# A change to a kernel

A Trainium2 kernel in Tile. Each change is traced through the code before it is run; then its result is given, and at the end why.

## The inputs

From the reference program:

~~~python
D_MODEL = 2048
BATCH = 1
SEQ = 256
DEPTH = 1
GRID_W = 64
HEAD_DIM = 128
N_HEADS = D_MODEL // HEAD_DIM
N_HEADS_NA = N_HEADS // 4
N_HEADS_DIL = N_HEADS - N_HEADS_NA
W_NA = N_HEADS_NA * HEAD_DIM
W_DIL = N_HEADS_DIL * HEAD_DIM
NA_ROWS = 8
NA_COLS = 16
NA_QCOLS = 16
NA_KCOLS = NA_QCOLS + NA_COLS
DIL_PAIRS = ((128, 1), (512, 4), (2048, 16))
D_FF = 5632
PLE_DIM = 256
ROPE_THETA = 10000.0
EPS = 1e-6
NEG = -1e30
kernel_name = "hymba_style_na_dilated_macaron_encoder"
_drawn_inputs = setup_inputs
def setup_inputs(seed: int = 0) -> dict:
    key = jax.random.key(seed)
    ks = jax.random.split(key, 24)
    D = D_MODEL
    f32 = jnp.float32
    def nrm(k, shape, scale):
        return jax.random.normal(k, shape, f32) * scale
    def gain(k):
        return 1.0 + 0.05 * jax.random.normal(k, (DEPTH, D), f32)
    return {
        "x": nrm(ks[0], (BATCH, SEQ, D), 1.0),
        "p": nrm(ks[1], (DEPTH, BATCH, SEQ, PLE_DIM), 1.0),
        "ffn1_pre_g": gain(ks[2]),
        "ffn1_w_gate": nrm(ks[3], (DEPTH, D, D_FF), D ** -0.5),
        "ffn1_w_up": nrm(ks[4], (DEPTH, D, D_FF), D ** -0.5),
        "ffn1_w_down": nrm(ks[5], (DEPTH, D_FF, D), D_FF ** -0.5),
        "ffn1_post_g": gain(ks[6]),
        "mix_pre_g": gain(ks[7]),
        "w_qkv": nrm(ks[8], (DEPTH, D, 3 * D), D ** -0.5),
        "na_rpb": nrm(ks[9], (DEPTH, N_HEADS_NA, 2 * NA_ROWS - 1, 2 * NA_COLS - 1), 0.1),
        "out_g": gain(ks[10]),
        "w_o": nrm(ks[11], (DEPTH, D, D), D ** -0.5),
        "mix_post_g": gain(ks[12]),
        "ffn2_pre_g": gain(ks[13]),
        "ffn2_w_gate": nrm(ks[14], (DEPTH, D, D_FF), D ** -0.5),
        "ffn2_w_up": nrm(ks[15], (DEPTH, D, D_FF), D ** -0.5),
        "ffn2_w_down": nrm(ks[16], (DEPTH, D_FF, D), D_FF ** -0.5),
        "ffn2_post_g": gain(ks[17]),
        "ple_pre_g": gain(ks[18]),
        "w_ple_gate": nrm(ks[19], (DEPTH, D, D), D ** -0.5),
        "w_ple_proj": nrm(ks[20], (DEPTH, PLE_DIM, D), PLE_DIM ** -0.5),
        "ple_post_g": gain(ks[21]),
    }
def setup_inputs(seed=0):
    import zlib
    import numpy as np
    out = dict(_drawn_inputs(seed))
    spreads = {}
    factors = {'ffn2_pre_g': 2.84, 'ffn2_post_g': 4.12, 'ple_pre_g': 18.896, 'ple_post_g': 3.03}
    for name, (base, spread) in spreads.items():
        noise = np.random.default_rng([zlib.crc32(name.encode()), seed]).standard_normal(out[name].shape)
        drawn = base * np.exp(spread * noise) if base else spread * noise
        out[name] = __import__('jax').numpy.asarray(drawn.astype(out[name].dtype))
    for name, factor in factors.items():
        out[name] = (out[name] * factor).astype(out[name].dtype)
    return out
~~~

## The kernel

This version passes the check below.

~~~python
from contextlib import ExitStack
import concourse.bass as bass
import concourse.tile as tile
from concourse import mybir
from concourse.masks import make_identity
from concourse._compat import with_exitstack
F32 = mybir.dt.float32
F32R = mybir.dt.float32r
AF = mybir.ActivationFunctionType
ALU = mybir.AluOpType
AX = mybir.AxisListType
PSUM = bass.MemoryType.PSUM
P = 128
D = 2048
S = 256
NT = S // P
DFF = 5632
PLE = 256
HD = 128
GW = 64
NB = 512
KB = NB // P
EPS = 1e-6
FF_GROUPS = (4, 4, 3)
SUPER = 8
MID = 3
BIG = 3.0e38
@with_exitstack
def encoder_layer(ctx: ExitStack, tc: tile.TileContext, a: dict, out: bass.AP):
    nc = tc.nc
    const = ctx.enter_context(tc.tile_pool(name="const", bufs=1))
    resid = ctx.enter_context(tc.tile_pool(name="resid", bufs=1))
    acts = ctx.enter_context(tc.tile_pool(name="acts", bufs=1))
    wpool = ctx.enter_context(tc.tile_pool(name="wpool", bufs=3))
    gpool = ctx.enter_context(tc.tile_pool(name="gpool", bufs=3))
    work = ctx.enter_context(tc.tile_pool(name="work", bufs=2))
    small = ctx.enter_context(tc.tile_pool(name="small", bufs=4))
    ps_acc = ctx.enter_context(tc.tile_pool(name="ps_acc", bufs=4, space=PSUM))
    ps_tr = ctx.enter_context(tc.tile_pool(name="ps_tr", bufs=2, space=PSUM))
    ps_o = ctx.enter_context(tc.tile_pool(name="ps_o", bufs=2, space=PSUM))
    ident = const.tile([P, P], F32, name="ident")
    make_identity(nc, ident)
    mhalf = const.tile([P, 8], F32, name="mhalf")
    nc.gpsimd.memset(mhalf, -0.5)
    def load_pairs(w, r0, nk, c0, g, piece=4):
        pairs = []
        for k0 in range(0, nk, piece):
            n = min(piece, nk - k0)
            raw = wpool.tile([P, 4, NB], F32, name="raw", bufs=3)
            rows_ = w[r0 + k0 * P : r0 + (k0 + n) * P, c0 : c0 + NB]
            raw_loads.append(nc.sync.dma_start(raw[:, :n], rows_.rearrange("(k p) n -> p k n", p=P)))
            for j in range(0, n, 2):
                wh = wpool.tile([P, 2, NB], F32R, name="wh", bufs=6)
                wl = wpool.tile([P, 2, NB], F32R, name="wl", bufs=6)
                if g is None:
                    nc.scalar.copy(wh, raw[:, j : j + 2])
                    nc.vector.tensor_tensor(wl, raw[:, j : j + 2], wh.bitcast(F32), op=ALU.subtract)
                else:
                    for i in range(2):
                        k = r0 // P + k0 + j + i
                        nc.scalar.activation(wh[:, i], raw[:, j + i], AF.Copy, scale=g[:, k : k + 1])
                        nc.vector.scalar_tensor_tensor(
                            wl[:, i], raw[:, j + i], g[:, k : k + 1], wh[:, i].bitcast(F32),
                            op0=ALU.mult, op1=ALU.subtract,
                        )
                pairs.append((wh, wl))
        return pairs
    later, raw_loads = [], []
    def product(acc, lhs, w, r0, c0, g=None, first=True, last=True, step=SUPER, ahead=None, mid=None, jobs=True):
        nk = len(lhs)
        s0 = 0
        while s0 < nk:
            n = (nk - s0) % step or step
            if ahead is not None:
                ahead()
            pairs = load_pairs(w, r0 + s0 * P, n, c0, g)
            for t in range(NT):
                tok = slice(t * P, (t + 1) * P)
                for k in range(n):
                    if mid is not None and t == NT - 1 and s0 + n == nk and k == n - MID:
                        mid()
                    wh, wl = pairs[k // 2]
                    xh, xl = lhs[s0 + k]
                    lead = first and s0 + k == 0
                    tail = last and s0 + k == nk - 1
                    nc.tensor.matmul(acc[t], xh[:, tok], wh[:, k % 2], start=lead, stop=False)
                    nc.tensor.matmul(acc[t], xl[:, tok], wh[:, k % 2], start=False, stop=False)
                    nc.tensor.matmul(acc[t], xh[:, tok], wl[:, k % 2], start=False, stop=tail)
            s0 += n
            if jobs:
                for job in later:
                    job()
                later.clear()
    def accs(name):
        return [ps_acc.tile([P, NB], F32, name=f"{name}{t}", tag="acc") for t in range(NT)]
    def gain(g, c0, name):
        t = gpool.tile([P, NB], F32, name=name, tag="gain")
        nc.sync.dma_start(t, bass.AP(tensor=g.tensor, offset=g.offset + c0, ap=[[0, P], [1, NB]]))
        return t
    def rsqrt_mean(v, n, scale):
        m = small.tile([P, 1], F32, name="m")
        r = small.tile([P, 1], F32, name="r", bufs=16)
        c = scale * scale
        nc.vector.tensor_reduce(m, v, axis=AX.X, op=ALU.add)
        nc.vector.tensor_scalar(m, m, c / n, c * EPS, op0=ALU.mult, op1=ALU.add)
        nc.gpsimd.tensor_tensor(r, m, mhalf[:, :1], op=ALU.pow)
        return r
    def squares(x, acc_col):
        sq = work.tile([P, NB], F32, name="sq", tag="sq")
        nc.scalar.activation(sq, x, AF.Square, accum_out=acc_col)
    def transposed_split(x, hi, lo, t):
        tr = ps_tr.tile([P, KB, P], F32, name="tr", tag="tr")
        for k in range(KB):
            nc.tensor.transpose(tr[:, k], x[:, k * P : (k + 1) * P], ident)
        tok = slice(t * P, (t + 1) * P)
        nc.scalar.copy(hi[:, :, tok], tr)
        nc.vector.tensor_tensor(lo[:, :, tok], tr, hi[:, :, tok].bitcast(F32), op=ALU.subtract)
    def new_split(pool, name, bufs):
        hi = pool.tile([P, KB, S], F32R, name=f"{name}_h", tag=f"{name}_h", bufs=bufs)
        lo = pool.tile([P, KB, S], F32R, name=f"{name}_l", tag=f"{name}_l", bufs=bufs)
        return hi, lo
    def rows(blocks):
        return [(hi[:, k], lo[:, k]) for hi, lo in blocks for k in range(KB)]
    h = resid.tile([P, NT, D], F32, name="h")
    row_g = const.tile([P, 5, D // P], F32, name="row_g")
    nc.sync.dma_start(row_g, a["row_gT"].rearrange("p (i k) -> p i k", i=5))
    xT = a["xT"].rearrange("(k p) s -> p k s", p=P)
    x_blocks = [new_split(acts, "u", D // NB) for _ in range(D // NB)]
    x_load = iter(range(0, D // P, 2))
    def load_x():
        k = next(x_load)
        hi, lo = (u[:, k % KB : k % KB + 2] for u in x_blocks[k // KB])
        xb = work.tile([P, 2, S], F32, name="xb", tag="hg")
        nc.sync.dma_start(xb, xT[:, k : k + 2])
        nc.scalar.copy(hi, xb)
        nc.vector.tensor_tensor(lo, xb, hi.bitcast(F32), op=ALU.subtract)
    h_load = iter(range(NT))
    def load_h():
        t = next(h_load)
        with tc.issue_after(raw_loads[-1].ins):
            nc.sync.dma_start(h[:, t], a["x"][t * P : (t + 1) * P])
    def prenorm_factor(t):
        ss = small.tile([P, D // NB], F32, name="ssh")
        for b in range(D // NB):
            squares(h[:, t, b * NB : (b + 1) * NB], ss[:, b : b + 1])
        return rsqrt_mean(ss, D, 1.0)
    def residual(fg, ssf, scale, blocks, rs):
        blocks += [new_split(acts, "u", D // NB) for _ in range(D // NB)]
        r = []
        for b0 in range(0, D // NB, 2):
            for t in range(NT):
                if b0 == 0:
                    r.append(rsqrt_mean(ssf[t], D, scale))
                for b in range(b0, b0 + 2):
                    cols = slice(b * NB, (b + 1) * NB)
                    nc.vector.scalar_tensor_tensor(
                        h[:, t, cols], fg[:, t, cols], r[t], h[:, t, cols], op0=ALU.mult, op1=ALU.add
                    )
                    transposed_split(h[:, t, cols], *blocks[b], t)
                yield
        later.append(lambda: rs.extend(prenorm_factor(t) for t in range(NT)))
    def square_sums():
        return [small.tile([P, D // NB], F32, name="ssf") for _ in range(NT)]
    def swiglu(pool, f, ssf, res, blocks, rs, g_pre, w_gate, w_up, w_down, g_post):
        lhs = rows(blocks)
        f0 = 0
        for gi, ng in enumerate(FF_GROUPS):
            hid = []
            for nb in range(f0, f0 + ng):
                gate, up = accs("gate"), accs("up")
                gs = []
                def gate_out():
                    for t in range(NT):
                        s = pool.tile([P, NB], F32, name="sig")
                        nc.scalar.activation(s, gate[t], AF.Sigmoid, scale=rs[t])
                        y = pool.tile([P, NB], F32, name="gs", bufs=3)
                        nc.vector.scalar_tensor_tensor(
                            y, gate[t], rs[t], s, op0=ALU.mult, op1=ALU.mult
                        )
                        gs.append(y)
                if rs is None:
                    product(gate, lhs, w_gate, 0, nb * NB, g=g_pre, step=2, ahead=load_x)
                    product(up, lhs, w_up, 0, nb * NB, g=g_pre, ahead=load_h)
                    rs = [prenorm_factor(t) for t in range(NT)]
                    gate_out()
                else:
                    product(gate, lhs, w_gate, 0, nb * NB, g=g_pre)
                    gate_out()
                    product(up, lhs, w_up, 0, nb * NB, g=g_pre)
                split = new_split(pool, "hid", 4)
                for t in range(NT):
                    y = pool.tile([P, NB], F32, name="hm")
                    nc.vector.scalar_tensor_tensor(y, up[t], rs[t], gs[t], op0=ALU.mult, op1=ALU.mult)
                    later.append(lambda y=y, split=split, t=t: transposed_split(y, *split, t))
                hid.append(split)
            last = gi == len(FF_GROUPS) - 1
            hrows = rows(hid)
            for b in range(D // NB):
                gp = gain(g_post, b * NB, "g_post") if last else None
                acc = accs("down")
                def down_out(t):
                    f_t = f[:, t, b * NB : (b + 1) * NB]
                    if gi == 0:
                        nc.scalar.copy(f_t, acc[t])
                    else:
                        nc.vector.tensor_tensor(f_t, f_t, acc[t], op=ALU.add)
                    if last:
                        squares(f_t, ssf[t][:, b : b + 1])
                        nc.vector.tensor_tensor(f_t, f_t, gp, op=ALU.mult)
                def mid():
                    down_out(0)
                    if last and b == D // NB - 1:
                        next(res)
                product(acc, hrows, w_down, f0 * NB, b * NB, mid=mid)
                down_out(1)
            f0 += ng
    with tc.tile_pool(name="ffn1", bufs=2) as pool:
        f = pool.tile([P, NT, D], F32, name="f", bufs=1)
        ssf, u_blocks, u_rs = square_sums(), [], []
        res = residual(f, ssf, 2.0, u_blocks, u_rs)
        swiglu(
            pool, f, ssf, res, x_blocks, None, row_g[:, 0],
            a["ffn1_w_gate"], a["ffn1_w_up"], a["ffn1_w_down"], a["ffn1_post_g"],
        )
        list(res)
    rs = u_rs
    mix = ctx.enter_context(ExitStack())
    pool = mix.enter_context(tc.tile_pool(name="mix", bufs=1))
    with ExitStack() as att:
        mconst = att.enter_context(tc.tile_pool(name="mconst", bufs=1))
        attn = att.enter_context(tc.tile_pool(name="attn", bufs=1))
        dil_bias = mconst.tile([P, NT, S], F32, name="dil_bias")
        nc.sync.dma_start(dil_bias, a["dil_bias"].rearrange("(t p) k -> p t k", p=P))
        na_mask = attn.tile([P, NT, S], F32, name="na_mask", tag="y", bufs=2)
        nc.sync.dma_start(na_mask, a["na_mask"].rearrange("(t p) k -> p t k", p=P))
        na_bias = mconst.tile([P, NT, 4, S], F32, name="na_bias")
        flip = mconst.tile([P, P], F32, name="flip")
        nc.sync.dma_start(flip, a["flip"])
        rpb = a["rpb_pad"]
        n_h, n_dr, n_dc = rpb.shape
        for t in range(NT):
            for h0 in range(0, n_h, 2):
                raw = attn.tile([P, 2, S], F32, name="na_raw", tag="pr", bufs=2)
                for j in range(2):
                    for i in range(2):
                        r = 2 * t + i
                        src = bass.AP(
                            tensor=rpb.tensor,
                            offset=rpb.offset + ((h0 + j) * n_dr + 7 - r) * n_dc,
                            ap=[[1, GW], [n_dc, S // GW], [1, GW]],
                        )
                        nc.sync.dma_start(
                            raw[i * GW : (i + 1) * GW, j].rearrange("p (a c) -> p a c", c=GW), src
                        )
                tr = ps_tr.tile([P, 2, S], F32, name="tr", tag="tr")
                nc.tensor.matmul(tr, flip, raw, start=True, stop=True)
                for j in range(2):
                    nc.vector.tensor_tensor(na_bias[:, t, h0 + j], tr[:, j], na_mask[:, t], op=ALU.add)
        rope = mconst.tile([P, NT, 2, HD], F32, name="rope")
        nc.sync.dma_start(rope, a["rope"].rearrange("(t p) c d -> p t c d", p=P))
        lhs = rows(u_blocks)
        rq = []
        def query_factor():
            for t in range(NT):
                r = small.tile([P, 1], F32, name="rq", bufs=2)
                nc.vector.tensor_scalar(r, rs[t], HD**-0.5, 0.0, op0=ALU.mult, op1=ALU.add)
                rq.append(r)
        later.append(query_factor)
        def heads_transposed(acc, fac, rotate, name):
            xT_ = attn.tile([P, KB, S], F32, name=name)
            def turn(y, t):
                tr = ps_tr.tile([P, KB, P], F32, name="tr", tag="tr")
                for k in range(KB):
                    nc.tensor.transpose(tr[:, k], y[:, k].rearrange("p a d -> p (a d)"), ident)
                nc.scalar.copy(xT_[:, :, t * P : (t + 1) * P], tr)
            for t in range(NT):
                y = attn.tile([P, KB, 2, HD // 2], F32, name="y", tag="y", bufs=2)
                src = acc[t].rearrange("p (h a d) -> p h a d", a=2, d=HD // 2)
                if rotate:
                    z = work.tile([P, KB, 2, HD // 2], F32, name="z", tag="sq")
                    cos = rope[:, t, 0].unsqueeze(1).broadcast_to([P, KB, HD])
                    nsin = rope[:, t, 1, : HD // 2].unsqueeze(1).broadcast_to([P, KB, HD // 2])
                    sin = rope[:, t, 1, HD // 2 :].unsqueeze(1).broadcast_to([P, KB, HD // 2])
                    nc.vector.scalar_tensor_tensor(
                        y.rearrange("p h a d -> p h (a d)"), acc[t].rearrange("p (h d) -> p h d", d=HD),
                        fac[t], cos, op0=ALU.mult, op1=ALU.mult,
                    )
                    nc.vector.scalar_tensor_tensor(
                        z[:, :, 0], src[:, :, 1], fac[t], nsin, op0=ALU.mult, op1=ALU.mult
                    )
                    nc.vector.scalar_tensor_tensor(
                        z[:, :, 1], src[:, :, 0], fac[t], sin, op0=ALU.mult, op1=ALU.mult
                    )
                    nc.vector.tensor_tensor(y, y, z, op=ALU.add)
                else:
                    nc.scalar.activation(y, src, AF.Copy, scale=fac[t])
                later.append(lambda y=y, t=t: turn(y, t))
            return xT_
        def attend(qT, kT, v, bias, o_split):
            for t in range(NT):
                tok = slice(t * P, (t + 1) * P)
                o = ps_o.tile([P, KB, HD], F32, name="o")
                den = small.tile([P, KB], F32, name="den")
                for h0 in range(0, KB, 2):
                    sc = ps_tr.tile([P, 2, S], F32, name="sc", tag="tr")
                    pr = attn.tile([P, 2, S], F32, name="pr", bufs=2)
                    for j in range(2):
                        hh = h0 + j
                        nc.tensor.matmul(sc[:, j], qT[:, hh, tok], kT[:, hh], start=True, stop=True)
                    for j in range(2):
                        hh = h0 + j
                        sb = attn.tile([P, S], F32, name="sb", bufs=2)
                        nmax = small.tile([P, 1], F32, name="nmax")
                        nc.vector.tensor_tensor_reduce(
                            sb, sc[:, j], bias(t, hh), -1.0, BIG,
                            op0=ALU.add, op1=ALU.min, accum_out=nmax,
                        )
                        nc.scalar.activation(
                            pr[:, j], sb, AF.Exp, bias=nmax, scale=-1.0, accum_out=den[:, hh : hh + 1]
                        )
                    pt = ps_tr.tile([P, 2, NT, P], F32, name="pt", tag="tr")
                    for j in range(2):
                        for kt in range(NT):
                            nc.tensor.transpose(pt[:, j, kt], pr[:, j, kt * P : (kt + 1) * P], ident)
                    pts = attn.tile([P, 2, NT, P], F32, name="pts", bufs=2)
                    nc.scalar.copy(pts, pt)
                    for j in range(2):
                        hh = h0 + j
                        for kt in range(NT):
                            nc.tensor.matmul(
                                o[:, hh], pts[:, j, kt], v[:, kt, hh * HD : (hh + 1) * HD],
                                start=kt == 0, stop=kt == NT - 1,
                            )
                sq = work.tile([P, KB, HD], F32, name="sq", tag="sq")
                nc.scalar.activation(sq, o, AF.Square)
                ss = small.tile([P, KB], F32, name="sso")
                nc.vector.tensor_reduce(ss, sq, axis=AX.X, op=ALU.add)
                d2 = small.tile([P, KB], F32, name="d2")
                nc.vector.scalar_tensor_tensor(d2, den, HD * EPS, den, op0=ALU.mult, op1=ALU.mult)
                nc.vector.tensor_tensor(ss, ss, d2, op=ALU.add)
                nc.vector.tensor_scalar(ss, ss, 1.0 / HD, 0.0, op0=ALU.mult, op1=ALU.add)
                ro = small.tile([P, KB], F32, name="ro")
                nc.gpsimd.tensor_tensor(ro, ss, mhalf[:, :KB], op=ALU.pow)
                on = work.tile([P, KB, HD], F32, name="on", tag="hg")
                nc.vector.tensor_tensor(
                    on, o, ro.unsqueeze(2).broadcast_to([P, KB, HD]), op=ALU.mult
                )
                on = on.rearrange("p h d -> p (h d)")
                later.append(lambda on=on, t=t: transposed_split(on, *o_split, t))
        w_na, w_dil = 4 * HD, 12 * HD
        o_blocks = []
        for g in range(4):
            if g == 0:
                c = (0, w_na, 2 * w_na)
            else:
                c = tuple(3 * w_na + i * w_dil + (g - 1) * NB for i in range(3))
            acc = accs("q")
            product(acc, lhs, a["w_qkv"], 0, c[0], g=row_g[:, 1])
            qT = heads_transposed(acc, rq, g > 0, "qT")
            acc = accs("k")
            product(acc, lhs, a["w_qkv"], 0, c[1], g=row_g[:, 1])
            kT = heads_transposed(acc, rs, g > 0, "kT")
            acc = accs("v")
            product(acc, lhs, a["w_qkv"], 0, c[2], g=row_g[:, 1])
            v = attn.tile([P, NT, NB], F32, name="v")
            for t in range(NT):
                nc.scalar.activation(v[:, t], acc[t], AF.Copy, scale=rs[t])
            o_split = new_split(pool, "hid", 4)
            if g == 0:
                bias = lambda t, hh: na_bias[:, t, hh]
            else:
                bias = lambda t, hh: dil_bias[:, t]
            attend(qT, kT, v, bias, o_split)
            o_blocks.append(o_split)
    lhs = rows(o_blocks)
    pool2 = mix.enter_context(tc.tile_pool(name="mix_f", bufs=1))
    f = pool2.tile([P, NT, D], F32, name="f")
    ssf, u_blocks, rs = square_sums(), [], []
    res = residual(f, ssf, 1.0, u_blocks, rs)
    early = 12
    def mix_out(b, acc, t, gp):
        squares(acc[t], ssf[t][:, b : b + 1])
        nc.vector.tensor_tensor(f[:, t, b * NB : (b + 1) * NB], acc[t], gp, op=ALU.mult)
    started = []
    for b in range(2):
        acc = accs("mo")
        product(acc, lhs[:early], a["w_o"], 0, b * NB, g=row_g[:, 4], last=False, jobs=b > 0)
        started.append(acc)
    for b in range(D // NB):
        gp = gain(a["mix_post_g"], b * NB, "g_post")
        acc = started[b] if b < 2 else accs("mo")
        def mid():
            mix_out(b, acc, 0, gp)
            if b == D // NB - 1:
                next(res)
        k0 = early if b < 2 else 0
        product(acc, lhs[k0:], a["w_o"], k0 * P, b * NB, g=row_g[:, 4], first=k0 == 0, mid=mid)
        mix_out(b, acc, 1, gp)
    list(res)
    mix.close()
    ffn2 = ctx.enter_context(ExitStack())
    f_pool = ffn2.enter_context(tc.tile_pool(name="f2", bufs=1, side="right"))
    p_pool = ctx.enter_context(tc.tile_pool(name="p", bufs=1))
    p_h = p_pool.tile([P, PLE // P, S], F32R, name="p_h")
    p_l = p_pool.tile([P, PLE // P, S], F32R, name="p_l")
    with tc.tile_pool(name="ffn2", bufs=2) as pool:
        pT = pool.tile([P, PLE // P, S], F32, name="pT", tag="hm")
        nc.sync.dma_start(pT, a["pT"].rearrange("(k p) s -> p k s", p=P))
        nc.scalar.copy(p_h, pT)
        nc.vector.tensor_tensor(p_l, pT, p_h.bitcast(F32), op=ALU.subtract)
        f = f_pool.tile([P, NT, D], F32, name="f")
        ssf, ple_blocks, ple_rs = square_sums(), [], []
        res = residual(f, ssf, 2.0, ple_blocks, ple_rs)
        swiglu(
            pool, f, ssf, res, u_blocks, rs, row_g[:, 2],
            a["ffn2_w_gate"], a["ffn2_w_up"], a["ffn2_w_down"], a["ffn2_post_g"],
        )
    pool = ctx.enter_context(tc.tile_pool(name="ple", bufs=1))
    p_rows = [(p_h[:, k], p_l[:, k]) for k in range(PLE // P)]
    pp = []
    for b in range(D // NB):
        acc = accs("pp")
        product(acc, p_rows, a["w_ple_proj"], 0, b * NB)
        for t in range(NT):
            y = pool.tile([P, NB], F32, name="pp", bufs=NT * D // NB)
            nc.scalar.copy(y, acc[t])
            pp.append(y)
    list(res)
    ffn2.close()
    rs = ple_rs
    lhs = rows(ple_blocks)
    z = pool.tile([P, NT, D], F32, name="z")
    ssz = square_sums()
    for b in range(D // NB):
        cols = slice(b * NB, (b + 1) * NB)
        gp = gain(a["ple_post_g"], b * NB, "g_post")
        acc = accs("pg")
        product(acc, lhs, a["w_ple_gate"], 0, b * NB, g=row_g[:, 3])
        for t in range(NT):
            s = pool.tile([P, NB], F32, name="sig", bufs=2)
            nc.scalar.activation(s, acc[t], AF.Sigmoid, scale=rs[t])
            nc.vector.tensor_tensor(s, s, pp[b * NT + t], op=ALU.mult)
            squares(s, ssz[t][:, b : b + 1])
            nc.vector.tensor_tensor(z[:, t, cols], s, gp, op=ALU.mult)
    for t in range(NT):
        r = rsqrt_mean(ssz[t], D, 1.0)
        for b in range(D // NB):
            cols = slice(b * NB, (b + 1) * NB)
            nc.vector.scalar_tensor_tensor(
                z[:, t, cols], z[:, t, cols], r, h[:, t, cols], op0=ALU.mult, op1=ALU.add
            )
            nc.sync.dma_start(out[t * P : (t + 1) * P, cols], z[:, t, cols])
def _shape_constants():
    import numpy as np
    inv = np.float32(10000.0) ** (-np.arange(0, HD, 2, dtype=np.float32) / np.float32(HD))
    ang = np.arange(S, dtype=np.float32)[:, None] * inv.astype(np.float32)[None, :]
    cos, sin = np.cos(ang).astype(np.float32), np.sin(ang).astype(np.float32)
    rope = np.stack([cos, cos, -sin, sin], axis=1).reshape(S, 2, HD)
    i, j = np.arange(S)[:, None], np.arange(S)[None, :]
    count = np.zeros((S, S), np.int64)
    for window, dil in ((128, 1), (512, 4), (2048, 16)):
        reach = window // (2 * dil)
        count += ((i - j) % dil == 0) & (np.abs(i // dil - j // dil) <= reach)
    dil_bias = np.where(count > 0, np.log(np.maximum(count, 1)), -1e30).astype(np.float32)
    qc, kc = np.arange(S)[:, None] % GW, np.arange(S)[None, :] % GW
    q0 = np.clip(qc - 8, 0, GW - 16)
    na_mask = np.where((kc >= q0) & (kc < q0 + 16), 0.0, -1e30).astype(np.float32)
    p = np.arange(P)
    flip = (p[None, :] == (p // GW * GW + GW - 1 - p % GW)[:, None]).astype(np.float32)
    return {"rope": rope, "dil_bias": dil_bias, "na_mask": na_mask, "flip": flip}
_WEIGHTS = [
    "ffn1_w_gate", "ffn1_w_up", "ffn1_w_down", "w_qkv", "w_o",
    "ffn2_w_gate", "ffn2_w_up", "ffn2_w_down", "w_ple_gate", "w_ple_proj",
]
_ROW_GAINS = ["ffn1_pre_g", "mix_pre_g", "ffn2_pre_g", "ple_pre_g", "out_g"]
_GAINS = ["ffn1_post_g", "mix_post_g", "ffn2_post_g", "ple_post_g"]
def kernel(**inputs):
    import numpy as np
    import concourse.bacc as bacc
    from concourse.bass_utils import run_bass_kernel_spmd
    x = np.asarray(inputs["x"])[0]
    arrays = {
        "x": x,
        "xT": x.T,
        "pT": np.asarray(inputs["p"])[0, 0].T,
        "row_gT": np.concatenate(
            [np.asarray(inputs[n])[0].reshape(D // P, P).T for n in _ROW_GAINS], axis=1
        ),
        "rpb_pad": np.pad(np.asarray(inputs["na_rpb"])[0], ((0, 0), (0, 0), (48, 48))),
    }
    for name in _WEIGHTS + _GAINS:
        arrays[name] = np.asarray(inputs[name])[0]
    arrays.update(_shape_constants())
    arrays = {k: np.ascontiguousarray(v) for k, v in arrays.items()}
    nc = bacc.Bacc("TRN2", target_bir_lowering=False, num_devices=1)
    aps = {
        k: nc.dram_tensor(f"in_{k}", v.shape, mybir.dt.from_np(v.dtype), kind="ExternalInput").ap()
        for k, v in arrays.items()
    }
    out = nc.dram_tensor("out", (S, D), F32, kind="ExternalOutput").ap()
    with tile.TileContext(nc) as tc:
        encoder_layer(tc, aps, out)
    r = run_bass_kernel_spmd(nc, [{f"in_{k}": v for k, v in arrays.items()}], core_ids=[0])
    return r.results[0]["out"].reshape(1, S, D)
~~~

## The check

Each version is built for the chip and then run in the instruction-level simulator with its race detector on. The run must end, and the outputs must be finite and agree with the reference within bounds. A version can fail by a data race, a semaphore race, a deadlock, NaN or inf, wrong values, a read of memory that it has not written, or a refusal by the build. The simulator fills memory that was never written with NaN and refuses most reads of bytes that still belong to an earlier tile. Tile gives a tile its slot at its first write; tiles of one tag take their slots in the order in which the code first writes them, while other ready work may be reordered; a deadlock over slots is found when the kernel is built. The race detector takes semaphore waits and drains, with what follows from them, as order. Queue order serves between TensorE's matmuls and transposes, except in the row-tile case below; on another engine it does not order a compute instruction's write after an earlier compute instruction's read, whatever the distance. It also counts as data races, when nothing orders them, two engines on one PSUM bank and 32-partition quadrant, reads included; two matmuls from different row tiles of one tiling mode into one bank and quadrant; and two Pool instructions in which different Q7 cores both read or both write the same 16 partitions, the cores being counted from each operand's start partition. A wait on an engine's compute instruction covers its earlier compute instructions. Most reads of SBUF or PSUM bytes last written under another tensor's name are refused, padding included.

## Change 1, to the kernel above

~~~diff
--- before.py
+++ after.py
@@ -50,8 +50,8 @@
             rows_ = w[r0 + k0 * P : r0 + (k0 + n) * P, c0 : c0 + NB]
             raw_loads.append(nc.sync.dma_start(raw[:, :n], rows_.rearrange("(k p) n -> p k n", p=P)))
             for j in range(0, n, 2):
-                wh = wpool.tile([P, 2, NB], F32R, name="wh", bufs=6)
-                wl = wpool.tile([P, 2, NB], F32R, name="wl", bufs=6)
+                wh = wpool.tile([P, 2, NB], F32R, name="wh", bufs=7)
+                wl = wpool.tile([P, 2, NB], F32R, name="wl", bufs=7)
                 if g is None:
                     nc.scalar.copy(wh, raw[:, j : j + 2])
                     nc.vector.tensor_tensor(wl, raw[:, j : j + 2], wh.bitcast(F32), op=ALU.subtract)
@@ -66,13 +66,12 @@
                 pairs.append((wh, wl))
         return pairs
     later, raw_loads = [], []
-    def product(acc, lhs, w, r0, c0, g=None, first=True, last=True, step=SUPER, ahead=None, mid=None, jobs=True):
+    def product(acc, lhs, w, r0, c0, g=None, first=True, last=True, steps=None, ahead=None, mid=None, jobs=True):
         nk = len(lhs)
         s0 = 0
-        while s0 < nk:
-            n = (nk - s0) % step or step
+        for n in steps or [nk % SUPER] * (nk % SUPER > 0) + [SUPER] * (nk // SUPER):
             if ahead is not None:
-                ahead()
+                ahead(s0)
             pairs = load_pairs(w, r0 + s0 * P, n, c0, g)
             for t in range(NT):
                 tok = slice(t * P, (t + 1) * P)
@@ -126,17 +125,18 @@
     nc.sync.dma_start(row_g, a["row_gT"].rearrange("p (i k) -> p i k", i=5))
     xT = a["xT"].rearrange("(k p) s -> p k s", p=P)
     x_blocks = [new_split(acts, "u", D // NB) for _ in range(D // NB)]
-    x_load = iter(range(0, D // P, 2))
-    def load_x():
-        k = next(x_load)
+    def load_x(k):
+        if k % 2:
+            return
         hi, lo = (u[:, k % KB : k % KB + 2] for u in x_blocks[k // KB])
         xb = work.tile([P, 2, S], F32, name="xb", tag="hg")
         nc.sync.dma_start(xb, xT[:, k : k + 2])
         nc.scalar.copy(hi, xb)
         nc.vector.tensor_tensor(lo, xb, hi.bitcast(F32), op=ALU.subtract)
-    h_load = iter(range(NT))
-    def load_h():
-        t = next(h_load)
+    def load_h(k):
+        t = k // KB - NT
+        if t < 0:
+            return
         with tc.issue_after(raw_loads[-1].ins):
             nc.sync.dma_start(h[:, t], a["x"][t * P : (t + 1) * P])
     def prenorm_factor(t):
@@ -179,8 +179,8 @@
                         )
                         gs.append(y)
                 if rs is None:
-                    product(gate, lhs, w_gate, 0, nb * NB, g=g_pre, step=2, ahead=load_x)
-                    product(up, lhs, w_up, 0, nb * NB, g=g_pre, ahead=load_h)
+                    product(gate, lhs, w_gate, 0, nb * NB, g=g_pre, steps=[1, 1] + [2] * 7, ahead=load_x)
+                    product(up, lhs, w_up, 0, nb * NB, g=g_pre, steps=[4] * 4, ahead=load_h)
                     rs = [prenorm_factor(t) for t in range(NT)]
                     gate_out()
                 else:
@@ -233,7 +233,9 @@
         nc.sync.dma_start(dil_bias, a["dil_bias"].rearrange("(t p) k -> p t k", p=P))
         na_mask = attn.tile([P, NT, S], F32, name="na_mask", tag="y", bufs=2)
         nc.sync.dma_start(na_mask, a["na_mask"].rearrange("(t p) k -> p t k", p=P))
-        na_bias = mconst.tile([P, NT, 4, S], F32, name="na_bias")
+        na_bias = [
+            pool.tile([P, KB, S], F32, name="na_bias", tag=f"hid_{x}", bufs=4) for x in "hl"
+        ]
         flip = mconst.tile([P, P], F32, name="flip")
         nc.sync.dma_start(flip, a["flip"])
         rpb = a["rpb_pad"]
@@ -255,7 +257,7 @@
                 tr = ps_tr.tile([P, 2, S], F32, name="tr", tag="tr")
                 nc.tensor.matmul(tr, flip, raw, start=True, stop=True)
                 for j in range(2):
-                    nc.vector.tensor_tensor(na_bias[:, t, h0 + j], tr[:, j], na_mask[:, t], op=ALU.add)
+                    nc.vector.tensor_tensor(na_bias[t][:, h0 + j], tr[:, j], na_mask[:, t], op=ALU.add)
         rope = mconst.tile([P, NT, 2, HD], F32, name="rope")
         nc.sync.dma_start(rope, a["rope"].rearrange("(t p) c d -> p t c d", p=P))
         lhs = rows(u_blocks)
@@ -367,7 +369,7 @@
                 nc.scalar.activation(v[:, t], acc[t], AF.Copy, scale=rs[t])
             o_split = new_split(pool, "hid", 4)
             if g == 0:
-                bias = lambda t, hh: na_bias[:, t, hh]
+                bias = lambda t, hh: na_bias[t][:, hh]
             else:
                 bias = lambda t, hh: dil_bias[:, t]
             attend(qT, kT, v, bias, o_split)
@@ -400,9 +402,8 @@
     mix.close()
     ffn2 = ctx.enter_context(ExitStack())
     f_pool = ffn2.enter_context(tc.tile_pool(name="f2", bufs=1, side="right"))
-    p_pool = ctx.enter_context(tc.tile_pool(name="p", bufs=1))
-    p_h = p_pool.tile([P, PLE // P, S], F32R, name="p_h")
-    p_l = p_pool.tile([P, PLE // P, S], F32R, name="p_l")
+    p_h = work.tile([P, PLE // P, S], F32R, name="p_h", tag="hg")
+    p_l = work.tile([P, PLE // P, S], F32R, name="p_l", tag="hg")
     with tc.tile_pool(name="ffn2", bufs=2) as pool:
         pT = pool.tile([P, PLE // P, S], F32, name="pT", tag="hm")
         nc.sync.dma_start(pT, a["pT"].rearrange("(k p) s -> p k s", p=P))
~~~

### Trace

**Step 1. Hunks in order.**
- `wh`, `wl`: `bufs` 6 → 7, each slot [P, 2, 512] fp32 = 4 KiB.
- `product`: the `step` loop becomes a list `steps`, and `ahead()` becomes `ahead(s0)`.
- `load_x(k)`, `load_h(k)`: iterators replaced by arithmetic on the k-tile index. They touch `x_blocks`, tag `hg` and `h`.
- First `swiglu` block: gate uses `steps=[1, 1] + [2] * 7`, up uses `[4] * 4`.
- `na_bias`: one tile in `mconst` becomes two tiles in `mix`, tags `hid_h` and `hid_l`. The write and the lambda are re-indexed.
- `p_h`, `p_l`: moved from pool `p` to `work`, tag `hg`.

**Step 2. Default step list.** Does `[nk % SUPER] * (nk % SUPER > 0) + [SUPER] * (nk // SUPER)` match the old sizes?
- nk=16: old 16%8=0 → 8, then 8. New [8, 8].
- nk=12: old 4, then 8. New [4, 8].
- nk=4: [4]. nk=2: [2].

All agree, and `s0 += n` is still in the body. `mid` fires at `k == n - MID`, which is k=5 for n=8 and k=1 for n=4, inside the last chunk. The calls with custom lists pass no `mid`.

**Step 3. `load_x` indices.** With [1, 1, 2×7] the values of `s0` are 0, 1, 2, 4, ..., 14, and the sizes sum to 16.
- s0=0: loads k-tiles 0 and 1 into `x_blocks[0]`.
- s0=1: odd, so it returns. Tile 1 is already loaded.
- s0=2: loads tiles 2 and 3.
- s0=8: `x_blocks[2]`, tiles 0:2 of that block.
- s0=14: `x_blocks[3][:, 2:4]`.

Every lhs row is written before its matmul is traced.

**Step 4. `load_h` indices.** `s0` is 0, 4, 8, 12 and `t = k // KB - NT` gives -2, -1, 0, 1. Both halves of `h` are loaded, before `prenorm_factor` reads them. `raw_loads[-1]` exists, since the gate product has already appended to the list.

**Step 5. Chunks of one tile in `load_pairs`.** The gate product calls `load_pairs(w, 0, 1, c0, g)`. Which parts of `raw` are written and which are read?
- `for k0 in range(0, nk, piece)`: k0=0, n=min(4, 1)=1.
- The write is `nc.sync.dma_start(raw[:, :n], ...)`, which covers `raw[:, 0]` only: 512 fp32, or 2 KiB of the 8 KiB slot.
- `for j in range(0, n, 2)`: j=0 only.
- Here `g` is `row_g[:, 0]`, not None, so the branch runs `for i in range(2)`.
- i=0: reads `raw[:, 0]`, which is written.
- i=1: `nc.scalar.activation(wh[:, i], raw[:, j + i], AF.Copy, ...)` reads `raw[:, 1]`. The `scalar_tensor_tensor` into `wl[:, 1]` reads it too.

Does any other line write `raw[:, 1]` of this tile? The DMA is the only writer of `raw`, and `[:n]` stops at index 1. This is the very first `raw` tile of the kernel, so no earlier occupant of that slot exists either. `wpool` is open from the start, and only const, resid and acts tiles precede it, in their own pools. The bytes are therefore never written.

The second one-tile chunk (s0=1) takes the second `raw` slot and repeats the fault. Its gain index is k=1+i, so `g[:, 2:3]` is in range, but `raw[:, 1]` is again unwritten.

In the passing version every n is even (2, 4 or 8), so `raw[:, j + 1]` was always inside `[:n]`. The new list is what makes n odd.

**Step 6. Is the junk harmless downstream?** The matmul loop uses `for k in range(n)` with n=1, so only `wh[:, 0]` and `wl[:, 0]` reach TensorE. The NaN fill lands in `wh[:, 1]` and `wl[:, 1]` and is not multiplied. Output values would survive, but both the ScalarE and the VectorE instruction do read unwritten memory, and the check fails a version for that read itself.

**Step 7. `na_bias` slots.** Tag `hid_h` sees first writes in the order na_bias[0], o0, o1, o2, o3: five tiles over four slots. o3 needs the slot of na_bias[0], whose last read is in `attend` for g=0. o3's first write comes from the jobs queued after `attend` for g=3, so no cycle forms. Tag `hid_l` behaves the same with na_bias[1]. Each tile is 4×256×4 = 4 KiB, equal to the split tiles. Both `h0` values fill all four heads of `na_bias[t]`.

**Step 8. `p_h`, `p_l` in `hg`.** Two slots, each 2×256×4 = 2 KiB, the same as `xb` and `on`. The last `on` jobs drain in the first w_o product that has `jobs` true. No `hg` tile is requested after `p_h` and `p_l`, so holding both until the `pp` products blocks nothing.

**Step 9. Space, in bytes per partition.** Small tiles are counted at 32 bytes.
- Base: const 864, h 16384, u 32768, wpool 24576+57344=81920, gain 6144, work 8192, small 1600. Total 147872.
- ffn pools: 16384+4096+6144+32768+4096 = 63488, total 211360.
- Attention: mix 32768, mconst 4608, attn 26624, total 211872.

The Trainium skill's SBUF page gives about 208 KiB usable, 212992 bytes. Attention's total is the same as before the change (+8192 −8192), and the ffn total lies under it, so the allocation fits.

**Step 10. Forecast.** Build, slots and index arithmetic hold. The certain fault is the first weight chunk: `raw[:, :1]` is loaded and `raw[:, 1]` is read by the `AF.Copy` activation. It is met on every schedule at the start of the run. The simulator's NaN fill could make it surface as a NaN on the way, but the cause is a read of never-written memory, so that is the forecast.

Verdict before the run: it reads memory that it has not written, or goes out of bounds (chance of passing: 3 in 100).

### Result

The version read memory that it had not written, or went out of bounds.

~~~text
RuntimeError: Attempt to read data for sbuf tensor raw_117 (id: 22) accessed memory that's uninitialized
~~~

## Trying a fix

Step 5 found this fault: `raw_117` (id 22) is likely the `raw` tile of a one-tile chunk, of which only `raw[:, :1]` is loaded. The pair loop must stop at `n`; the `g is None` branch takes a fixed two as well, so both are bounded.

~~~diff
--- before.py
+++ after.py
@@ -53,9 +53,10 @@
                 wh = wpool.tile([P, 2, NB], F32R, name="wh", bufs=7)
                 wl = wpool.tile([P, 2, NB], F32R, name="wl", bufs=7)
+                m = min(2, n - j)
                 if g is None:
-                    nc.scalar.copy(wh, raw[:, j : j + 2])
-                    nc.vector.tensor_tensor(wl, raw[:, j : j + 2], wh.bitcast(F32), op=ALU.subtract)
+                    nc.scalar.copy(wh[:, :m], raw[:, j : j + m])
+                    nc.vector.tensor_tensor(wl[:, :m], raw[:, j : j + m], wh[:, :m].bitcast(F32), op=ALU.subtract)
                 else:
-                    for i in range(2):
+                    for i in range(m):
                         k = r0 // P + k0 + j + i
                         nc.scalar.activation(wh[:, i], raw[:, j + i], AF.Copy, scale=g[:, k : k + 1])
~~~

With `m` equal to 1 in the two one-tile chunks, only `raw[:, 0]` is read and only `wh[:, 0]` and `wl[:, 0]` are written, which is all the matmuls take. Elsewhere `m` is 2 as before. Tile counts and space do not change, and the build already succeeded. The remaining risk is a later fault hidden by this one, in the shared `hid_h`, `hid_l` or `hg` slots. Chance of passing: 91 in 100.

The patched version passed the check.

The run confirms the cure. `m` removes the read, adds no order and gives up no part of the change; the patched version was not run on a chip. In the `g is None` branch `m` is always 2, so its odd case stays untested. `load_x` is another place to mend: `if k % 2` would skip k-tile 2 for `steps` that begin `[1, 2]`.

## Why change 1 failed

The check's ban on reading unwritten memory decides the case, even for bytes whose results go unused. Before the change, even chunks of 2, 4 or 8 tiles protected these lines.

On a chip (not run) the code points to no harm. The stray values would reach only `wh[:, 1]` and `wl[:, 1]`, and `for k in range(n)` never multiplies those. Later two-tile chunks rewrite both halves of their slots, so only the checker objects.

The trace in hindsight. The forecast was right, and step 5 decided it. Step 6 rightly kept the junk out of the products.

One side remark in step 5 is false: "only const, resid and acts tiles precede it". `ahead(s0)` runs `load_x(0)` before `load_pairs`, so `xb` in `work` is written first too, while `h` in `resid` is not yet written. The conclusion stands, since none of these is in `wpool`. Step 7 is loose on one point: `later.append` queues the jobs of o3 inside `attend` for g=3, not after it. They run after it, so the order that step 7 rests on stands.

Recounted, the sums 147872, 211360 and 211872 and the step lists hold. The patched version keeps all the other hunks and passed, which bears out for the check the conclusions of steps 7, 8 and 9 on slots and space.

To carry over. When a change introduces a chunk size that is no multiple of the group the code handles at once, compare the extent each load writes with the extent every later instruction reads, even where the surplus is never used.
